# A change to a kernel

A Trainium2 kernel in raw Bass. Each change is traced through the code before it is run; then its result is given, and at the end why.

## The inputs

From the reference program:

~~~python
D_MODEL = 1024
BATCH = 1
SEQ = 512
DEPTH = 2
GRID_W = 64
CTX_LEN = 256
N_MIXERS = 4
HEAD_DIM = 64
ATTN_SCALE = HEAD_DIM ** -0.5
ROPE_THETA = 10000.0
NORM_EPS = 1e-6
Q_BLOCK = 128
N_MOD = 6
DA_HEADS = D_MODEL // (2 * HEAD_DIM)
NA_HEADS = D_MODEL // HEAD_DIM
NA_ROWS_MAX = 8
NA_COLS = 16
LRU_WIDTH = D_MODEL
LRU_BLOCK = 256
LRU_BLOCKS = LRU_WIDTH // LRU_BLOCK
LRU_CONV = 4
LRU_C = 8.0
GQA_Q_HEADS = D_MODEL // HEAD_DIM
GQA_KV_HEADS = GQA_Q_HEADS // 4
D_FF = 4 * D_MODEL
N_META = 16
BLOCK = 128
WINDOW = 128
RET_HEADS = 8
RET_QK_DIM = D_MODEL // 16
RET_V_DIM = D_MODEL // 8
ATT_Q_HEADS = 8
ATT_KV_HEADS = 2
ATT_GROUP = ATT_Q_HEADS // ATT_KV_HEADS
ATT_HEAD_DIM = D_MODEL // 16
ROPE_DIM = ATT_HEAD_DIM // 4
ROPE_THETA_2 = 500000.0
XPOS_THETA = 10000.0
D_FF_2 = 4 * D_MODEL
EPS = 1e-6
NEG_INF = -1e30
RET_QK = RET_HEADS * RET_QK_DIM
RET_V = RET_HEADS * RET_V_DIM
ATT_Q = ATT_Q_HEADS * ATT_HEAD_DIM
ATT_KV = ATT_KV_HEADS * ATT_HEAD_DIM
def setup_inputs(seed=0):
    out = dict(first_inputs(seed))
    for name, value in second_inputs(seed + 1).items():
        if name != "x":
            out[name + "_2"] = value
    return out
def setup_inputs(seed=0):
    import zlib
    import numpy as np
    out = dict(_drawn_inputs(seed))
    spreads = {}
    factors = {'norm1_g': 7.991,
     'a_q_norm_g': 8.0,
     'a_k_norm_g': 8.0,
     'a_lambda_q1': 4.96,
     'a_lambda_k1': 7.683,
     'a_lambda_q2': 4.882,
     'a_lambda_k2': 6.884,
     'a_subln_g': 3.7,
     'b_q_norm_g': 8.0,
     'b_k_norm_g': 8.0,
     'b_rpb': 23.563,
     'norm_mix_post_2': 7.536,
     'norm_ff_pre_2': 2.99,
     'norm_ff_post_2': 9.009,
     'attn_sink_2': 8.0}
    for name, (base, spread) in spreads.items():
        noise = np.random.default_rng([zlib.crc32(name.encode()), seed]).standard_normal(out[name].shape)
        drawn = base * np.exp(spread * noise) if base else spread * noise
        out[name] = jnp.asarray(drawn.astype(out[name].dtype))
    for name, factor in factors.items():
        out[name] = (out[name] * factor).astype(out[name].dtype)
    return out
~~~

## The kernel

This version passes the check below. Parts that the changes do not touch are left out, as marked.

~~~python
import itertools
from contextlib import ExitStack
import numpy as np
import concourse.bass as bass
from concourse import mybir
F32 = mybir.dt.float32
F32R = mybir.dt.float32r
ALU = mybir.AluOpType
ACT = mybir.ActivationFunctionType
AX = mybir.AxisListType.X
P = 128
D = 1024
KT = D // P
N_LAT, N_CTX, N_META = 512, 256, 16
N_ALL = N_LAT + N_CTX
N_HYB = N_META + N_LAT
# ... lines 17 to 20 left out
NEG = -1e30
LAM_INIT = 0.8 - 0.6 * float(np.exp(-0.3 * 0))
# ... lines 23 to 32 left out
N_VEC = _at
# ... lines 34 to 53 left out
    def then_inc(self, sem, value):
        return self
    def wait_ge(self, sem, value):
        return self
    def matmul(self, *a, **k):
        return self
    transpose = activation = tensor_tensor = tensor_scalar = scalar_tensor_tensor = matmul
    tensor_reduce = tensor_copy = reciprocal = memset = bn_stats = bn_aggr = dma_start = matmul
class Signals:
    def __init__(self, new):
        self.new, self.sems, self.count, self.place, self.newest = new, {}, {}, {}, {}
    def begin(self):
        self.count, self.newest = {}, {}
    def tick(self, sem, *events, by=1):
        if sem not in self.sems:
            self.sems[sem] = self.new("s_" + sem)
        self.count[sem] = self.count.get(sem, 0) + by
        here = (self.sems[sem], self.count[sem])
        self.newest[sem.split("_")[0]] = here
        for event in events:
            self.place[event] = here
        return self.sems[sem], by
    def at(self, *event):
        return self.place.get(event, (None, 0))
    def note(self, engine, *event):
        if engine in self.newest:
            self.place[event] = self.newest[engine]
# ... lines 81 to 83 left out
    def wait_ge(self, sem, value):
        if value > self.passed.get(id(sem), 0):
            self.passed[id(sem)] = value
            self.engine.wait_ge(sem, value)
# ... lines 88 to 124 left out
def run(pieces):
    for _ in pieces:
        pass
# ... lines 128 to 152 left out
def cost_T(tok, kt=KT):
# ... lines 154 to 159 left out
def program(nc, t):
    stack = ExitStack()
    with stack:
        base = nc.sbuf_base + (-nc.sbuf_base) % 64
        limit = nc.sbuf_top
        def sb(name, shape, dt, offset):
            size = int(np.prod(shape[1:])) * 4
            assert base + offset + size <= limit, (name, base + offset + size - limit)
            return nc.alloc_sbuf_tensor_at(name, shape, dt, offset=base + offset)
        CH = KT * P * 4
        N_RAW, N_SPLIT, LOOK = 3, 3, 2
# ... lines 171 to 173 left out
        o_h = o_x + KT * (N_META + N_ALL) * 4
        HB = KT * N_ALL * 4
        o_r = o_h + 2 * HB
# ... lines 177 to 183 left out
        X = sb("residual", [P, KT, N_META + N_ALL], F32, o_x)
        SCR = sb("scratch", [P, 6, N_ALL], F32, o_scr)
# ... lines 186 to 190 left out
        SHARED = con("shape_constants", t["con_shared"].shape[1])
        VEC = con("vectors", N_VEC)
        ident, perm_axial = SHARED[:, 0:128], SHARED[:, 128:256]
        col_in, col_out = SHARED[:, 256:320], SHARED[:, 320:384]
        ones, pair_ones, quarters = SHARED[:, 384:385], SHARED[:, 385:387], SHARED[:, 387:389]
        near = con("modulation_or_window_mask", 3 * P)[:, :]
        CS = near[:, 0:8 * 32]
        csp = CS.rearrange("p (k s) -> p k s", s=32)
        ROWS = [near[:, 8 * 32:8 * 32 + P], con("mod_rows", P)[:, :]]
        MOD = [con(f"mod{i}", 96) for i in range(2)]
        GS = con("gain_scale", 16)
        LOGD = con("log_decay", 32)
        LAMN = con("neg_lambda", 1)
        SUBG = con("subln_gain", 1)
# ... lines 205 to 210 left out
        SMALL = con("small", 32)
# ... lines 212 to 214 left out
        def vec(name, j=0, n=1):
            return VEC[:, VEC_COLS[name] + j:VEC_COLS[name] + j + n]
# ... lines 217 to 222 left out
        H_HI = sb("h_hi", [P, KT, N_ALL], F32R, o_h)
        H_LO = sb("h_lo", [P, KT, N_ALL], F32R, o_h + HB)
# ... lines 225 to 236 left out
        SQH = SCR[:, 4:6, :]
# ... lines 238 to 264 left out
        near_meta = near_meta[0:N_META]
        W_S = SCR[:, :, :].rearrange("p a b -> p (a b)")
        S_ = [W_S[:, 416 * i:416 * i + 416] for i in range(2)]
        P_ = [W_S[:, 832 + 416 * i:832 + 416 * i + 416] for i in range(2)]
        PT = [W_S[:, 1664 + 512 * i:1664 + 512 * i + 512] for i in range(2)]
# ... lines 270 to 275 stand in the diff
        ALL, LAT, HYBRID = Tokens(N_ALL), Tokens(N_LAT), Tokens(N_HYB)
        ROW_TILES = [(N_META + P * i, P) for i in range(4)] + [(0, N_META)]
        DIFF = [(hh, qt) for hh in range(2) for qt in range(6)]
# ... lines 279 to 295 left out
        def segments(n):
            return [(0, N_LAT, 0)] + ([(N_LAT, n, 1)] if n > N_LAT else [])
        def x_all(k, n):
            return X[:, k, N_META:N_META + n]
        def x_hyb(k):
            return X[:, k, 0:N_HYB]
        def mod(layer, v, k, s):
            j = 2 * (KT * v + k) + s
            return MOD[layer][:, j:j + 1]
# ... lines 305 to 307 left out
        order, number, split_slot, done_with, pair_of = [], {}, {}, {}, {}
        def tensor_program(e):
# ... lines 310 to 319 left out
            def take(job):
                turn[0] += 1
                assert len(taken) < 3
                while turn[0] % 3 in taken:
                    turn[0] += 1
                p = turn[0] % 3
                if holder[p] is not None:
                    e.wait_ge(*at("free", holder[p]))
                holder[p] = job
                taken.add(p)
                pair_of[job] = p
                return PAIR[p]
            def close(job):
                taken.discard(pair_of[job])
# ... lines 334 to 365 left out
            def product_N(job, key, xhi, xlo, tiles, ready):
# ... lines 367 to 372 left out
                for t_, (lo, c, to) in enumerate(tiles):
                    for k in range(KT):
# ... lines 375 to 377 left out
                        for i, (a, b) in enumerate(((h, xhi), (h, xlo), (l, xhi))):
                            m = e.matmul(view[0:c, to:to + P], b[:, k, lo:lo + c], a[:, k, :],
                                         start=(k == 0 and i == 0), stop=(k == KT - 1 and i == 2))
                    if t_ == len(tiles) - 1:
                        m.then_inc(*tick("pe_product", ("prod", job)))
# ... lines 383 to 389 stand in the diff
                    m = e.matmul(STAT[0:n, i:i + 1], SCR[:, 5, lo:lo + n], ones,
                                 start=(i == 0), stop=True, skip_group_check=True)
                m.then_inc(*tick("pe_row", ("stat", norm)))
                job = ("bc", norm)
                view = take(job)
                e.wait_ge(*at("ri", norm))
                for i, (lo, n) in enumerate(tok.tiles):
# ... lines 397 to 403 stand in the diff
                for m0 in range(m_from, m_to, 2):
                    job = ("mod", layer, m0)
                    view = take(job)
                    for i in range(2):
                        n = weight((f"w_mod{layer}", m0 + i), split=False)
                        w = raw[n % N_RAW]
                        e.wait_ge(*at("raw", n))
                        e.wait_ge(*at("cs"))
# ... lines 412 to 414 left out
                        m.then_inc(*tick("pe_mod", ("modp", layer, m0 + i)))
                        done_with[n] = ("modp", layer, m0 + i)
                        yield 0.7
                    for i in range(2):
                        e.wait_ge(*at("rows", layer, m0 + i))
                        e.matmul(view[:, 512 * i + 256:512 * i + 258], ROWS[i][:, :], quarters, start=True,
# ... lines 421 to 426 stand in the diff
                def finish(hh, kind):
                    x = QK[b][:, 2 * kind + hh, 0:tok[kind].n]
                    sq = SQH[:, (2 * hh + kind) % 2, 0:tok[kind].n]
# ... lines 430 to 585 left out
            def mlp(name, xhi, xlo, hid, tok, w1, w2, ready, side=()):
# ... lines 587 to 592 left out
                    for m in range(KT):
                        run(product_T(("w2", name, q, m), (w2, KT * q + m), hid[0], hid[1], tok,
                                      lambda k: (("mh", name, q, k), ("ml", name, q, k))))
                        next(side, None)
# ... lines 597 to 603 stand in the diff
                mlp(("mlp", layer), H_HI, H_LO, HID, tok, f"w_mlp1_{layer}", f"w_mlp2_{layer}",
                    normed(("n2", layer)), side2)
            def rotate(job, x, perm, copied):
                view = take(job)
                e.wait_ge(*copied)
                e.wait_ge(*at("tables"))
                for lo, hi, to in HYBRID.spans:
# ... lines 611 to 613 left out
            def hybrid_layer(layer):
# ... lines 615 to 700 left out
                def turn_weights(i):
# ... lines 702 to 708 left out
                    e.transpose(view[0:N_META, 384:384 + nq], Pr[:, 1:17], ident[0:nq, 0:nq]).then_inc(
# ... lines 710 to 743 left out
                note("pe", "fence", "mixo", layer, "pe")
                for m_ in range(KT):
                    run(product_T(("mixo", layer, m_), (f"w_mix_o{layer}", m_), U_HI, U_LO, HYBRID,
                                  lambda k: (("xh", layer, k), ("xl", layer, k))))
                row_statistics(("mix", layer), HYBRID)
                row_statistics(("ff", layer), HYBRID)
                note("pe", "fence", "ff", layer, "pe")
# ... lines 751 to 758 stand in the diff
            note("pe", "fence", "hybrid", "pe")
            for layer in range(2):
                hybrid_layer(layer)
            note("pe", "all", "pe")
        def scalar_program(e):
            split_to = [0]
            def split_ahead(job_weight):
                i, ahead, n = job_weight, LOOK, job_weight
                while ahead and i + 1 < len(order) and i + 1 < n + N_RAW:
                    i += 1
                    ahead -= order[i][1]
                while split_to[0] <= i and split_to[0] < len(order):
                    n = split_to[0]
                    split_to[0] += 1
                    if order[n][1]:
                        s = split_slot[n]
                        kt = source(order[n][0]).shape[1] // P
                        e.wait_ge(*at("raw", n))
                        if s >= N_SPLIT:
                            e.wait_ge(*at(*done_with[by_slot[s - N_SPLIT]]))
                        e.activation(whi[s % N_SPLIT][:, 0:kt, :], raw[n % N_RAW][:, 0:kt, :], ACT.Copy).then_inc(
                            *tick("act_split", ("hi", n)))
# ... lines 781 to 789 left out
            def view_of(job):
                return PAIR[pair_of[job]] if job in pair_of else PAIR[0]
            def fence(*name):
                note("act", "fence", *name, "act")
                for other in OTHERS:
                    e.wait_ge(*at("fence", *name, other))
            def square(norm, before, k, x, done):
                n = x.shape[-1]
                e.wait_ge(*done)
                if k == 0:
                    e.wait_ge(*at("stat", before))
                    e.activation(SCR[:, 5, 0:n], x, ACT.Square).then_inc(*tick("act_norm", ("sq", norm, 0)))
                else:
                    e.wait_ge(*(at("sum", norm, k - 1) if k > 1 else at("sum", before, KT - 1)))
                    e.activation(SCR[:, 4, 0:n], x, ACT.Square).then_inc(*tick("act_norm", ("sq", norm, k)))
            def normalise(norm, shift_of, segs, hhi):
                n = segs[-1][1]
                for k in range(KT):
                    tmp = SCR[:, k % 2, 0:n]
                    e.wait_ge(*at("nt", norm, k))
                    for a, b, s in segs:
                        if shift_of is None:
                            m = e.activation(hhi[:, k, a:b], tmp[:, a:b], ACT.Copy)
# ... lines 813 to 818 stand in the diff
                    for i in range(2):
                        if order:
                            split_ahead(number[f"w_mod{layer}", m0 + i])
                        e.wait_ge(*at("modp", layer, m0 + i))
                        e.wait_ge(*(at("modq", layer, m0 + i - 2) if m0 else at("modq", layer - 1, 46 + i)))
                        e.activation(ROWS[i][:, :], view[:, 512 * i:512 * i + P], ACT.Copy).then_inc(
                            *tick("act_mod", ("rows", layer, m0 + i)))
                        yield 0.7
                    yield 0.2
            def project_heads(layer, g, w):
# ... lines 829 to 832 left out
                for hh in range(2):
                    for kind in range(2):
# ... lines 835 to 841 left out
                        e.activation(QK[b][:, 2 * kind + hh, 0:n], view[:, 0:n], ACT.Copy,
                                     scale=vec(gains[kind])).then_inc(*tick("act_proj", ("xq", layer, g, hh, kind)))
                        e.wait_ge(*(at("hst", layer, g, hh - 1, kind) if hh else
                                    at("hst", layer, g - 1, 1, kind) if g else at("stat", ("n1", layer))))
                        e.activation(SQH[:, (2 * hh + kind) % 2, 0:n], view[:, 0:n], ACT.Square).then_inc(
# ... lines 847 to 850 left out
                for hh in range(2):
# ... lines 852 to 854 left out
                    e.activation(V[b][:, :, P * hh:P * hh + P],
                                 view_of(job)[:, 0:N_ALL].rearrange("p (j c) -> p j c", c=P), ACT.Copy).then_inc(
# ... lines 857 to 982 left out
            def mlp(name, hid, tok, w1, w2, finish, side=()):
                side = iter(side)
                n = tok.n
                for q in range(4):
                    for m in range(KT):
# ... lines 988 to 993 left out
                        e.activation(tok.sbuf(SCR[:, j, 0:n]), tok.psum(view_of(job)), ACT.Relu).then_inc(
# ... lines 995 to 997 left out
                        e.activation(hid[0][:, m, 0:n], SCR[:, 2 + j, 0:n], ACT.Copy).then_inc(
# ... lines 999 to 1001 left out
                        run(product_T((w2, KT * q + m), tok))
                        finish(q, m)
                        next(side, None)
# ... lines 1005 to 1011 stand in the diff
                fence("mlp", layer)
                def finish(q, m):
                    if q == 3 and layer == 0:
                        square(("n1", 1), ("n2", 0), m, x_all(m, tok.n), at("xm", layer, q, m))
                mlp(("mlp", layer), HID, tok, f"w_mlp1_{layer}", f"w_mlp2_{layer}", finish, side2)
            def hybrid_layer(layer):
# ... lines 1018 to 1020 left out
                def ret_project(g):
                    b = g % 2
                    for kind, dst, sc in ((0, RQ, SCALE), (1, RK, 1.0)):
# ... lines 1024 to 1028 left out
                        e.activation(HYBRID.sbuf(dst[:, b, :]), HYBRID.psum(view_of(job)), ACT.Copy, scale=sc).then_inc(
                            *tick("act_proj", ("rx", layer, g, kind), ("free", job)))
                    for hh in range(2):
# ... lines 1032 to 1037 left out
                        e.activation(RV[b][0:N_META, 4, cols], view_of(job)[0:N_META, 512:640], ACT.Copy).then_inc(
# ... lines 1039 to 1147 left out
                for m_ in range(KT):
                    e.activation(OR_HI[:, m_, :], OR[:, m_, :], ACT.Copy).then_inc(*tick("act_split", ("rh", layer, m_)))
                for m_ in range(4):
                    e.activation(OA_HI[:, m_, :], OA[:, m_, :], ACT.Copy).then_inc(*tick("act_split", ("ah", layer, m_)))
                for m_ in range(KT):
                    j = m_ % 2
                    for part, gate, wo, kt in ((0, 30 + m_, (f"w_ret_o{layer}", m_), KT),
# ... lines 1155 to 1160 left out
                        e.activation(HYBRID.sbuf(TMP[:, 2 * part + j, :]), HYBRID.psum(view_of(job)),
                                     ACT.Sigmoid).then_inc(*tick("act_mix", ("gsig", layer, m_, part), ("free", job)))
                        run(product_T(wo, HYBRID, kt))
                fence("mixo", layer)
                for k in range(KT):
                    e.activation(U_HI[:, k, :], OR[:, k, :], ACT.Copy).then_inc(*tick("act_split", ("xh", layer, k)))
                for m_ in range(KT):
# ... lines 1168 to 1170 left out
                    e.activation(HYBRID.sbuf(MO[:, m_, :]), HYBRID.psum(view_of(job)), ACT.Copy).then_inc(
# ... lines 1172 to 1178 left out
                def finish(q, m):
                    if q == 0:
                        job = ("w2", ("ffn", layer), q, m)
                        e.wait_ge(*at("prod", job))
                        e.activation(HYBRID.sbuf(OR[:, m, :]), HYBRID.psum(view_of(job)), ACT.Copy).then_inc(
                            *tick("act_mlp", ("ffx", layer, 0, m), ("free", job)))
                    if q == 3:
                        square(("post", layer), ("ff", layer), m, OR[:, m, :], at("ffx", layer, 3, m))
                mlp(("ffn", layer), HYB_HID, HYBRID, f"w_ff1_{layer}", f"w_ff2_{layer}", finish)
# ... lines 1188 to 1213 stand in the diff
        NORMS = [("n1", 0), ("n2", 0), ("n1", 1), ("n2", 1)]
        NORMS += [(name, i) for i in range(2) for name in ("pre", "mix", "ff", "post")]
        norm_before = dict(zip(NORMS, [("none", 0)] + NORMS))
        def vector_program(e):
            split_to = [0]
            def split_ahead(n):
                i, ahead, last = n, LOOK, n + N_RAW
                while ahead and i + 1 < len(order) and i + 1 < last:
                    i += 1
                    ahead -= order[i][1]
                while split_to[0] <= i and split_to[0] < len(order):
                    n = split_to[0]
                    split_to[0] += 1
                    if order[n][1]:
                        s = split_slot[n] % N_SPLIT
                        kt = source(order[n][0]).shape[1] // P
                        e.wait_ge(*at("hi", n))
                        e.tensor_tensor(wlo[s][:, 0:kt, :], raw[n % N_RAW][:, 0:kt, :],
                                        whi[s][:, 0:kt, :].bitcast(F32), ALU.subtract).then_inc(
                            *tick("dve_split", ("lo", n)))
# ... lines 1234 to 1239 left out
            def view_of(job):
                return PAIR[pair_of[job]]
            def fence(*name):
                note("dve", "fence", *name, "dve")
                for other in OTHERS:
                    e.wait_ge(*at("fence", *name, other))
            def mean_square(norm, tok):
                tiles = len(tok.tiles)
                last = tok.tiles[-1][1]
                full = tiles if last == P else tiles - 1
                e.wait_ge(*at("cs0"))
                e.wait_ge(*at("stat", norm))
                e.wait_ge(*at("ri", norm_before[norm]))
                m = e.tensor_scalar(RS[:, 0:full], STAT[:, 0:full], 1.0 / D, EPS, ALU.mult, ALU.add)
                if full < tiles:
                    m = e.tensor_scalar(RS[0:last, full:tiles], STAT[0:last, full:tiles], 1.0 / D, EPS,
                                        ALU.mult, ALU.add)
                m.then_inc(*tick("dve_norm", ("rs", norm), ("free", ("stat", norm))))
            def normalise(norm, x_of, gain_of, shift_of, segs, hhi, hlo):
                n = segs[-1][1]
                view = view_of(("bc", norm))
                def low(k):
                    tmp = SCR[:, k % 2, 0:n]
                    if shift_of is None and k % 2:
                        return
                    e.wait_ge(*at("hh", norm, k))
                    for a, b, s in segs:
                        if shift_of is None:
                            m = e.tensor_tensor(hlo[:, k, a:b], tmp[:, a:b], hhi[:, k, a:b].bitcast(F32), ALU.subtract)
                        else:
                            m = e.scalar_tensor_tensor(
                                out=hlo[:, k, a:b], in0=tmp[:, a:b], scalar=shift_of(k, s),
                                in1=hhi[:, k, a:b].bitcast(F32), op0=ALU.add, op1=ALU.subtract)
                    m.then_inc(*tick("dve_norm", ("hl", norm, k)))
                e.wait_ge(*at("bc", norm))
                for k in range(KT):
                    tmp = SCR[:, k % 2, 0:n]
                    if k > 1:
                        e.wait_ge(*at("hl", norm, k - 2))
# ... lines 1279 to 1282 left out
                    m.then_inc(*tick("dve_norm", ("nt", norm, k), ("free", ("bc", norm))))
# ... lines 1284 to 1286 left out
            def modulation(layer, m_from, m_to):
                for m0 in range(m_from, m_to, 2):
                    view = view_of(("mod", layer, m0))
                    for i in range(2):
                        split_ahead(number[f"w_mod{layer}", m0 + i])
                        yield 0.7
                    for i in range(2):
                        m, c = m0 + i, 512 * i + 256
                        e.wait_ge(*at("modq", layer, m))
                        e.tensor_scalar(MOD[layer][:, 2 * m:2 * m + 2], view[:, c:c + 2],
# ... lines 1297 to 1302 stand in the diff
                e.wait_ge(*at("modd", layer, KT * (v + 1) - 1))
                e.wait_ge(*at("nt", norm_before[norm], KT - 1))
                for s in range(2):
                    m = e.scalar_tensor_tensor(out=gs[:, :, s], in0=sc[:, :, s], scalar=1.0,
                                               in1=vec(gain, KT * layer, KT), op0=ALU.add, op1=ALU.mult)
                m.then_inc(*tick("dve_norm", ("gs", norm)))
                e.wait_ge(*at("gs", norm))
            def norm_layer(layer, norm, gain, v_shift, v_scale, n):
                gain_scale(layer, norm, gain, v_scale)
                mean_square(norm, Tokens(n))
                normalise(norm, lambda k: x_all(k, n), lambda k, s: GS[:, 2 * k + s:2 * k + s + 1],
                          lambda k, s: mod(layer, v_shift, k, s), segments(n), H_HI, H_LO)
            def add_residual(layer, v, k, job, n, event, earlier):
                view = view_of(job)
                e.wait_ge(*at("prod", job))
                e.wait_ge(*at("modd", layer, 47))
# ... lines 1319 to 1322 left out
                m.then_inc(*tick("dve_norm", event, ("free", job)))
            def project_heads(layer, g, w):
# ... lines 1325 to 1328 left out
                def finish(hh, kind):
                    if layer == 0:
# ... lines 1331 to 1335 left out
                        e.tensor_tensor(r1, view_of(job)[:, 0:N_LAT], AXS, ALU.mult).then_inc(
# ... lines 1337 to 1339 left out
                        e.tensor_tensor(xl, r1, r2, ALU.add).then_inc(*tick("dve_proj", ("xr", layer, g, hh, kind)))
# ... lines 1341 to 1486 left out
            def mlp(name, hid, tok, w1, w2, finish, side=()):
                side = iter(side)
                n = tok.n
                for q in range(4):
                    for m in range(KT):
# ... lines 1492 to 1497 left out
                        e.tensor_tensor(SCR[:, 2 + j, 0:n], SCR[:, j, 0:n], SCR[:, j, 0:n], ALU.mult).then_inc(
                            *tick("dve_mlp", ("msq", name, q, m)))
                        e.wait_ge(*at("mh", name, q, m))
                        e.tensor_tensor(hid[1][:, m, 0:n], SCR[:, 2 + j, 0:n], hid[0][:, m, 0:n].bitcast(F32),
                                        ALU.subtract).then_inc(*tick("dve_mlp", ("ml", name, q, m)))
                        next(side, None)
                    for m in range(KT):
                        run(product_T((w2, KT * q + m), tok))
                        finish(q, m)
                        next(side, None)
# ... lines 1508 to 1514 stand in the diff
                name = ("mlp", layer)
                def finish(q, m):
                    add_residual(layer, 5, m, ("w2", name, q, m), n, ("xm", layer, q, m),
                                 at("xm", layer, q - 1, m))
                mlp(name, HID, q_tokens(layer), f"w_mlp1_{layer}", f"w_mlp2_{layer}", finish, side2)
            def rotate(x, job, sin, j, earlier, cos_part, event):
# ... lines 1521 to 1524 left out
                e.tensor_tensor(HYBRID.sbuf(r1), HYBRID.psum(view_of(job)), HYBRID.sbuf(sin), ALU.mult).then_inc(
# ... lines 1526 to 1528 left out
                e.tensor_tensor(x, r1, r2, ALU.add).then_inc(*tick("dve_proj", event))
            def post_norm(norm, y, gain):
                mean_square(norm, HYBRID)
                view = view_of(("bc", norm))
                e.wait_ge(*at("bc", norm))
                for k in range(KT):
# ... lines 1535 to 1537 left out
                    e.scalar_tensor_tensor(out=tmp, in0=y[:, k, :], scalar=gain(k), in1=view[:, 0:N_HYB],
                                           op0=ALU.mult, op1=ALU.mult).then_inc(
                        *tick("dve_norm", ("pt", norm, k), ("free", ("bc", norm))))
                    e.wait_ge(*at("pt", norm, k))
                    e.tensor_tensor(x_hyb(k), x_hyb(k), tmp, ALU.add).then_inc(*tick("dve_norm", ("px", norm, k)))
            def hybrid_layer(layer):
# ... lines 1544 to 1685 left out
                for m_ in range(4):
                    e.wait_ge(*at("ah", layer, m_))
                    e.tensor_tensor(OA_LO[:, m_, :], OA[:, m_, :], OA_HI[:, m_, :].bitcast(F32),
                                    ALU.subtract).then_inc(*tick("dve_split", ("al", layer, m_)))
                for m_ in range(KT):
                    j = m_ % 2
                    for part, gate, wo, kt in ((0, 30 + m_, (f"w_ret_o{layer}", m_), KT),
# ... lines 1693 to 1699 left out
                        e.tensor_tensor(HYBRID.sbuf(s_), HYBRID.psum(view_of(job)), HYBRID.sbuf(s_), ALU.mult).then_inc(
                            *tick("dve_mix", ("gated", layer, m_, part), ("free", job)))
                    e.wait_ge(*at("gated", layer, m_, 1))
                    e.tensor_tensor(OR[:, m_, :], TMP[:, j, :], TMP[:, 2 + j, :], ALU.add).then_inc(
                        *tick("dve_mix", ("mixed", layer, m_)))
                fence("mixo", layer)
                for k in range(KT):
                    e.wait_ge(*at("xh", layer, k))
                    e.tensor_tensor(U_LO[:, k, :], OR[:, k, :], U_HI[:, k, :].bitcast(F32), ALU.subtract).then_inc(
# ... lines 1709 to 1716 left out
                def finish(q, m):
                    if q:
# ... lines 1719 to 1721 left out
                        e.tensor_tensor(HYBRID.sbuf(OR[:, m, :]), HYBRID.psum(view_of(job)), HYBRID.sbuf(OR[:, m, :]),
                                        ALU.add).then_inc(*tick("dve_mlp", ("ffx", layer, q, m), ("free", job)))
                mlp(("ffn", layer), HYB_HID, HYBRID, f"w_ff1_{layer}", f"w_ff2_{layer}", finish)
                post_norm(("post", layer), OR, lambda k: vec("ff_post", KT * layer + k))
            e.memset(RS[:, :], 1.0)
            e.memset(MV[:, :], 1.0)
            e.memset(HS[:, :], 1.0)
# ... lines 1729 to 1751 stand in the diff
            fence("hybrid")
            for layer in range(2):
                hybrid_layer(layer)
            note("dve", "all", "dve")
        def pool_program(e):
            def fence(*name):
                note("pool", "fence", *name, "pool")
                for other in OTHERS:
                    e.wait_ge(*at("fence", *name, other))
            def add_square(norm, k, n):
                if k:
                    e.wait_ge(*at("sq", norm, k))
                    e.wait_ge(*at("sum", norm, k - 1))
                    e.tensor_tensor(SCR[:, 5, 0:n], SCR[:, 5, 0:n], SCR[:, 4, 0:n], ALU.add).then_inc(
                        *tick("pool_norm", ("sum", norm, k)))
            def inverse_rms(norm, tok):
# ... lines 1768 to 1770 left out
                e.wait_ge(*at("bc", norm_before[norm]))
                e.tensor_tensor(RI[:, 0:tiles], RS[:, 0:tiles], EXPO[:, 0:tiles], ALU.pow).then_inc(
                    *tick("pool_norm", ("ri", norm)))
            def normalise_odd(norm):
                for k in range(1, KT, 2):
                    e.wait_ge(*at("hh", norm, k))
                    e.tensor_tensor(U_LO[:, k, :], SCR[:, 1, 0:N_HYB], U_HI[:, k, :].bitcast(F32),
                                    ALU.subtract).then_inc(*tick("pool_norm", ("hl", norm, k)))
            def modulation(m_from, m_to):
                for m0 in range(m_from, m_to, 2):
                    yield 0.7
                    yield 0.7
                    yield 0.2
# ... lines 1784 to 1888 left out
            def hybrid_layer(layer):
# ... lines 1890 to 1925 left out
                def win_project(*tiles):
                    for i in tiles:
# ... lines 1928 to 1932 left out
                        e.tensor_tensor(TMP[:, 2 + i % 2, :], x, tab(2), ALU.mult).then_inc(
# ... lines 1934 to 1944 left out
                def score(i):
# ... lines 1946 to 1949 left out
                    e.tensor_copy(S_[i % 2][0:nq, 0:1], vec("sink", 8 * layer + 2 * pr + sub)[0:nq]).then_inc(
# ... lines 1951 to 1960 left out
                for k in range(KT):
                    add_square(("ff", layer), k, N_HYB)
# ... lines 1963 to 1965 left out
                for m_ in range(KT):
                    add_square(("post", layer), m_, N_HYB)
                inverse_rms(("post", layer), HYBRID)
# ... lines 1969 to 1983 stand in the diff
            fence("hybrid")
            e.dma_start(near, t["con_near"]).then_inc(*tick("dma_table", by=16))
            e.dma_start(TAB[:, :], t["con_hybrid"]).then_inc(*tick("dma_table", ("tables",), by=16))
            for k in range(KT):
                add_square(("pre", 0), k, N_HYB)
            for layer in range(2):
# ... lines 1990 to 1996 stand in the diff
                    e.wait_ge(*at("hi", n - N_RAW))
                    e.wait_ge(*at("lo", n - N_RAW))
                elif n >= N_RAW:
                    e.wait_ge(*at(*done_with[n - N_RAW]))
                e.dma_start(raw[n % N_RAW][:, 0:kt, :].rearrange("p k c -> p (k c)"), src).then_inc(
                    *tick(f"dma_raw{n % N_RAW}", ("raw", n), by=16))
            for engine in OTHERS:
                e.wait_ge(*at("all", engine))
            e.dma_start(t["out"], X[:, :, N_META:N_META + N_LAT]).then_inc(*tick("dma_out", ("stored",), by=16))
# ... lines 2006 to 2041 left out
def shape_constants():
# ... lines 2043 to 2062 left out
    quarters = (i[:, None] % 32 == np.arange(2)[None, :]).astype(f)
    shared = np.concatenate([np.eye(P, dtype=f), axial, inside, (1 - inside) * f(NEG),
                             ones, pair_ones, quarters], axis=1).astype(f)
    tok = np.arange(N_LAT)
# ... lines 2067 to 2083 left out
def layout(a):
# ... lines 2085 to 2088 left out
    rows = lambda x: np.ascontiguousarray(x.reshape(-1, KT, P).transpose(2, 1, 0))
# ... lines 2090 to 2127 left out
~~~

## The check

Each version is built for the chip and then run in the instruction-level simulator with its race detector on. The run must end, and the outputs must be finite and agree with the reference within bounds. A version can fail by a data race, a semaphore race, a deadlock, NaN or inf, wrong values, a read of memory that it has not written, or a refusal by the build. The simulator fills memory that was never written with NaN and refuses most reads of bytes that still belong to an earlier tile.

## Change 1, to the kernel above

~~~diff
--- before.py
+++ after.py
@@ -270,6 +270,9 @@
         QUERY_PAD = W_S[:, 2688:2944].rearrange("p (s c) -> p s c", s=2)
         def tab(j):
             return TAB[:, N_HYB * j:N_HYB * (j + 1)]
+        FIRST = [sb("first_weight0", [P, KT, P], F32, o_h + 2 * HB - CH)]
+        FIRST += [sb(f"first_weight{i}", [P, KT, P], F32, o_r + (i - 1) * CH) for i in range(1, 2 * KT)]
+        FIRST_ROWS = [SCR[:, 1 + i, 0:2 * P] for i in range(2)]
         signals = Signals(lambda name: stack.enter_context(nc.semaphore(name)))
         tick, at, note = signals.tick, signals.at, signals.note
         OTHERS = ("pe", "act", "dve", "pool")
@@ -383,7 +386,7 @@
                         done_with[n] = ("prod", job)
                     yield 24 * 2 * P * COL
                 close(job)
-            def row_statistics(norm, tok):
+            def row_statistics(norm, tok, held=False):
                 e.wait_ge(*at("sum", norm, KT - 1))
                 stat_bank(("stat", norm))
                 for i, (lo, n) in enumerate(tok.tiles):
@@ -397,7 +400,8 @@
                     m = e.matmul(view[:, lo:lo + n], spread(RI[0:n, i:i + 1], P), ident[0:n, 0:n],
                                  start=True, stop=True)
                 m.then_inc(*tick("pe_row", ("bc", norm)))
-                close(job)
+                if not held:
+                    close(job)
             def normed(norm):
                 return lambda k: (("hh", norm, k), ("hl", norm, k))
             def modulation(layer, m_from, m_to):
@@ -421,6 +425,36 @@
                                  stop=True).then_inc(*tick("pe_mod", ("modq", layer, m0 + i)))
                     close(job)
                     yield 0.2
+            def first_norm():
+                norm = ("n1", 0)
+                def rows(k):
+                    job = ("mod0", k)
+                    view = take(job)
+                    e.wait_ge(*at("first", k))
+                    e.wait_ge(*at("cs"))
+                    for i in range(2):
+                        for c in range(KT):
+                            m = e.matmul(view[32 * (c % 4):32 * (c % 4) + 32, P * i:P * i + P], csp[:, c, :],
+                                         FIRST[2 * k + i][:, c, :], start=(c < 4), stop=(c >= 4))
+                    m.then_inc(*tick("pe_mod", ("modp0", k)))
+                    return view
+                def columns_of(k, view):
+                    e.wait_ge(*at("shared"))
+                    e.wait_ge(*at("rows0", k))
+                    for i in range(2):
+                        m = e.matmul(view[:, 512 + 2 * i:514 + 2 * i], FIRST_ROWS[k % 2][:, P * i:P * i + P], quarters,
+                                     start=True, stop=True)
+                    m.then_inc(*tick("pe_mod", ("modq0", k)))
+                    close(("mod0", k))
+                view = rows(0)
+                for k in range(KT):
+                    behind = view
+                    if k + 1 < KT:
+                        view = rows(k + 1)
+                    if k == 1:
+                        row_statistics(norm, ALL, True)
+                    columns_of(k, behind)
+                close(("bc", norm))
             def project_heads(layer, g, w, ready):
                 tok = {0: q_tokens(layer), 1: ALL}
                 b = g % 2
@@ -597,7 +631,10 @@
                 run(side)
             def diffusion_layer(layer, side1, side2):
                 tok = q_tokens(layer)
-                row_statistics(("n1", layer), ALL)
+                if layer == 0:
+                    first_norm()
+                else:
+                    row_statistics(("n1", layer), ALL)
                 attention_layer(layer, side1)
                 row_statistics(("n2", layer), tok)
                 note("pe", "fence", "mlp", layer, "pe")
@@ -751,8 +788,6 @@
                 mlp(("ffn", layer), U_HI, U_LO, HYB_HID, HYBRID, f"w_ff1_{layer}", f"w_ff2_{layer}",
                     normed(("ff", layer)))
                 row_statistics(("post", layer), HYBRID)
-            run(modulation(0, 0, 2 * KT))
-            note("pe", "fence", "begin", "pe")
             diffusion_layer(0, modulation(0, 2 * KT, 6 * KT), modulation(1, 0, 6 * KT))
             note("pe", "fence", "next", "pe")
             diffusion_layer(1, (), ())
@@ -813,6 +848,34 @@
                         else:
                             m = e.activation(hhi[:, k, a:b], tmp[:, a:b], ACT.Identity, bias=shift_of(k, s))
                     m.then_inc(*tick("act_norm", ("hh", norm, k)))
+            def first_norm():
+                norm = ("n1", 0)
+                e.wait_ge(*at("x"))
+                e.wait_ge(*at("ctx"))
+                for k in range(KT):
+                    if k > 2:
+                        e.wait_ge(*at("sum", norm, k - 2))
+                    to = SCR[:, 3 + k % 2, :] if k else SCR[:, 5, :]
+                    e.activation(to, x_all(k, N_ALL), ACT.Square).then_inc(*tick("act_norm", ("sq", norm, k)))
+                e.wait_ge(*at("lam2"))
+                e.activation(SMALL[:, 2:4], SMALL[:, 0:2], ACT.Exp).then_inc(*tick("act_begin", ("lam3",)))
+                e.activation(LOGD[:, :], vec("decay", 0, 32), ACT.Exp).then_inc(*tick("act_begin", ("decay",)))
+                def high(k):
+                    e.wait_ge(*at("nt", norm, k))
+                    for a, b, s in segments(N_ALL):
+                        m = e.activation(H_HI[:, k, a:b], SCR[:, k % 2 * 4, a:b], ACT.Identity, bias=mod(0, 0, k, s))
+                    m.then_inc(*tick("act_norm", ("hh", norm, k)))
+                for k in range(KT):
+                    e.wait_ge(*at("modp0", k))
+                    if k > 1:
+                        e.wait_ge(*at("modq0", k - 2))
+                    e.activation(FIRST_ROWS[k % 2], view_of(("mod0", k))[:, 0:2 * P], ACT.Copy).then_inc(
+                        *tick("act_mod", ("rows0", k)))
+                    if k == 3 and order:
+                        split_ahead(0)
+                    if k:
+                        high(k - 1)
+                high(KT - 1)
             def modulation(layer, m_from, m_to):
                 for m0 in range(m_from, m_to, 2):
                     view = view_of(("mod", layer, m0))
@@ -1005,7 +1068,10 @@
                 run(side)
             def diffusion_layer(layer, side1, side2):
                 tok = q_tokens(layer)
-                normalise(("n1", layer), lambda k, s: mod(layer, 0, k, s), segments(N_ALL), H_HI)
+                if layer == 0:
+                    first_norm()
+                else:
+                    normalise(("n1", layer), lambda k, s: mod(layer, 0, k, s), segments(N_ALL), H_HI)
                 attention_layer(layer, side1)
                 e.wait_ge(*at("fence", "mlp", layer, "pe"))
                 normalise(("n2", layer), lambda k, s: mod(layer, 3, k, s), segments(tok.n), H_HI)
@@ -1188,26 +1254,17 @@
                 if layer == 0:
                     for k in range(KT):
                         square(("pre", 1), ("post", 0), k, x_hyb(k), at("px", ("post", 0), k))
-            if order:
-                split_ahead(0)
             for s, v in enumerate(("c", "c_ctx")):
-                e.wait_ge(*at("in"))
+                e.wait_ge(*at("vec"))
                 e.wait_ge(*at("cs0"))
                 m = e.activation(csp[:, :, s], vec(v, 0, 8), ACT.Silu)
             m.then_inc(*tick("act_begin", ("cs",)))
-            e.activation(LOGD[:, :], vec("decay", 0, 32), ACT.Exp).then_inc(*tick("act_begin", ("decay",)))
-            e.wait_ge(*at("lam2"))
-            e.activation(SMALL[:, 2:4], SMALL[:, 0:2], ACT.Exp).then_inc(*tick("act_begin", ("lam3",)))
-            for k in range(KT):
-                square(("n1", 0), ("none", 0), k, x_all(k, N_ALL), at("in"))
-            run(modulation(0, 0, 2 * KT))
-            fence("begin")
             diffusion_layer(0, modulation(0, 2 * KT, 6 * KT), modulation(1, 0, 6 * KT))
             fence("next")
             diffusion_layer(1, (), ())
             fence("hybrid")
             for k in range(KT):
-                square(("pre", 0), ("n2", 1), k, x_hyb(k), (None, 0))
+                square(("pre", 0), ("n2", 1), k, x_hyb(k), at("meta"))
             for layer in range(2):
                 hybrid_layer(layer)
             note("act", "all", "act")
@@ -1297,6 +1354,56 @@
                                         vec("b_mod", 48 * layer + m), None, ALU.add).then_inc(
                             *tick("dve_mod", ("modd", layer, m), ("free", ("mod", layer, m0))))
                     yield 0.2
+            def first_norm():
+                norm = ("n1", 0)
+                for k in range(1, KT):
+                    e.wait_ge(*at("sq", norm, k))
+                    e.wait_ge(*at("sum", norm, k - 1))
+                    e.tensor_tensor(SCR[:, 5, :], SCR[:, 5, :], SCR[:, 3 + k % 2, :], ALU.add).then_inc(
+                        *tick("dve_norm", ("sum", norm, k)))
+                mean_square(norm, ALL)
+                e.wait_ge(*at("lam3"))
+                e.tensor_tensor(SMALL[:, 4:5], SMALL[:, 3:4], SMALL[:, 2:3], ALU.subtract).then_inc(
+                    *tick("dve_begin", ("lam4",)))
+                e.wait_ge(*at("lam4"))
+                e.tensor_scalar(LAMN[:, :], SMALL[:, 4:5], LAM_INIT, None, ALU.subtract)
+                e.wait_ge(*at("decay"))
+                e.tensor_scalar(LOGD[:, :], LOGD[:, :], -1.0, None, ALU.mult)
+                e.tensor_scalar(SUBG[:, :], vec("subln"), 1.0 - LAM_INIT, None, ALU.mult).then_inc(
+                    *tick("dve_begin", ("subg",), ("logd",)))
+                e.wait_ge(*at("subg"))
+                view = view_of(("bc", norm))
+                ms = MOD[0][:, 0:4 * KT].rearrange("p (v k s) -> p v k s", v=2, s=2)
+                bias = vec("b_mod", 0, 2 * KT).rearrange("p (v k) -> p v k", v=2)
+                def low(k):
+                    e.wait_ge(*at("hh", norm, k))
+                    for a, b, s in segments(N_ALL):
+                        m = e.scalar_tensor_tensor(
+                            out=H_LO[:, k, a:b], in0=SCR[:, k % 2 * 4, a:b], scalar=mod(0, 0, k, s),
+                            in1=H_HI[:, k, a:b].bitcast(F32), op0=ALU.add, op1=ALU.subtract)
+                    m.then_inc(*tick("dve_norm", ("hl", norm, k)))
+                for k in range(KT):
+                    e.wait_ge(*at("modq0", k))
+                    e.tensor_tensor(ms[:, :, k, :], view_of(("mod0", k))[:, 512:516].rearrange("p (v s) -> p v s", v=2),
+                                    bias[:, :, k:k + 1].to_broadcast([P, 2, 2]), ALU.add).then_inc(
+                        *tick("dve_mod", ("modd", 0, k), ("free", ("mod0", k))))
+                    e.wait_ge(*at("modd", 0, k))
+                    e.tensor_scalar(GS[:, 2 * k:2 * k + 2], ms[:, 1, k, :], 1.0, vec("norm1", k), ALU.add,
+                                    ALU.mult).then_inc(*tick("dve_mod", ("gs0", k)))
+                    e.wait_ge(*at("gs0", k))
+                    e.wait_ge(*at("bc", norm))
+                    if k > 1:
+                        e.wait_ge(*at("hl", norm, k - 2))
+                    for a, b, s in segments(N_ALL):
+                        m = e.scalar_tensor_tensor(
+                            out=SCR[:, k % 2 * 4, a:b], in0=x_all(k, N_ALL)[:, a:b],
+                            scalar=GS[:, 2 * k + s:2 * k + s + 1], in1=view[:, a:b], op0=ALU.mult, op1=ALU.mult)
+                    m.then_inc(*tick("dve_norm", ("nt", norm, k), ("free", ("bc", norm))))
+                    if k == 3:
+                        split_ahead(0)
+                    if k:
+                        low(k - 1)
+                low(KT - 1)
             def gain_scale(layer, norm, gain, v):
                 gs = GS[:, :].rearrange("p (k s) -> p k s", s=2)
                 sc = MOD[layer][:, 2 * KT * v:2 * KT * (v + 1)].rearrange("p (k s) -> p k s", s=2)
@@ -1508,7 +1615,10 @@
                 run(side)
             def diffusion_layer(layer, side1, side2):
                 n = q_tokens(layer).n
-                norm_layer(layer, ("n1", layer), "norm1", 0, 1, N_ALL)
+                if layer == 0:
+                    first_norm()
+                else:
+                    norm_layer(layer, ("n1", layer), "norm1", 0, 1, N_ALL)
                 attention_layer(layer, side1)
                 norm_layer(layer, ("n2", layer), "norm2", 3, 4, n)
                 fence("mlp", layer)
@@ -1729,23 +1839,10 @@
             e.memset(CS[:, :], 0.0).then_inc(*tick("dve_begin", ("cs0",)))
             lam = SCR[:, 0, 0:256].rearrange("p (a c) -> p a c", a=4)
             both = SCR[:, 1, 0:128].rearrange("p (a c) -> p a c", a=2)
-            split_ahead(0)
-            e.wait_ge(*at("in"))
+            e.wait_ge(*at("lambdas"))
             e.tensor_tensor(both, lam[:, 0::2, :], lam[:, 1::2, :], ALU.mult).then_inc(*tick("dve_begin", ("lam1",)))
             e.wait_ge(*at("lam1"))
             e.tensor_reduce(SMALL[:, 0:2], both, AX, ALU.add).then_inc(*tick("dve_begin", ("lam2",)))
-            e.wait_ge(*at("decay"))
-            e.tensor_scalar(LOGD[:, :], LOGD[:, :], -1.0, None, ALU.mult).then_inc(*tick("dve_begin", ("logd",)))
-            e.wait_ge(*at("lam3"))
-            e.tensor_tensor(SMALL[:, 4:5], SMALL[:, 3:4], SMALL[:, 2:3], ALU.subtract).then_inc(
-                *tick("dve_begin", ("lam4",)))
-            e.wait_ge(*at("lam4"))
-            e.tensor_scalar(LAMN[:, :], SMALL[:, 4:5], LAM_INIT, None, ALU.subtract)
-            e.tensor_scalar(SUBG[:, :], vec("subln"), 1.0 - LAM_INIT, None, ALU.mult).then_inc(
-                *tick("dve_begin", ("subg",)))
-            e.wait_ge(*at("subg"))
-            run(modulation(0, 0, 2 * KT))
-            fence("begin")
             diffusion_layer(0, modulation(0, 2 * KT, 6 * KT), modulation(1, 0, 6 * KT))
             fence("next")
             diffusion_layer(1, (), ())
@@ -1969,15 +2066,11 @@
                 if layer == 0:
                     for k in range(KT):
                         add_square(("pre", 1), k, N_HYB)
-            for dst, name in ((SHARED[:, :], "con_shared"), (VEC[:, :], "vec"), (SCR[:, 0, 0:256], "lambdas"),
-                              (X[:, :, 0:N_META], "meta"), (X[:, :, N_META:N_META + N_LAT], "x"),
-                              (X[:, :, N_META + N_LAT:], "ctx")):
-                e.dma_start(dst, t[name]).then_inc(*tick("dma_in", ("in",), by=16))
+            e.dma_start(SHARED[:, :], t["con_shared"]).then_inc(*tick("dma_shared", ("shared",), by=16))
+            e.dma_start(SCR[:, 0, 0:256], t["lambdas"]).then_inc(*tick("dma_lambdas", ("lambdas",), by=16))
+            e.dma_start(X[:, :, 0:N_META], t["meta"]).then_inc(*tick("dma_meta", ("meta",), by=16))
             e.memset(EXPO[:, :], -0.5).then_inc(*tick("pool_norm", ("expo",)))
             e.dma_start(LCL[:, 0:1024], t["con_axial"]).then_inc(*tick("dma_table", ("axial",), by=16))
-            for k in range(KT):
-                add_square(("n1", 0), k, N_ALL)
-            fence("begin")
             diffusion_layer(0, modulation(2 * KT, 6 * KT))
             fence("next")
             diffusion_layer(1, ())
@@ -1990,7 +2083,18 @@
                 hybrid_layer(layer)
             note("pool", "all", "pool")
         def sync_program(e):
+            e.dma_start(VEC[:, :], t["vec"]).then_inc(*tick("dma_vec", ("vec",), by=16))
+            e.dma_start(X[:, :, N_META:N_META + N_LAT], t["x"]).then_inc(*tick("dma_x", ("x",), by=16))
+            e.dma_start(X[:, :, N_META + N_LAT:], t["ctx"]).then_inc(*tick("dma_ctx", ("ctx",), by=16))
+            def first_weights(*ks):
+                for k in ks:
+                    for i in range(2):
+                        e.dma_start(FIRST[2 * k + i][:, :, :].rearrange("p k c -> p (k c)"),
+                                    t["w_mod0"][KT * i + k]).then_inc(*tick(f"dma_first{k}", ("first", k), by=16))
+            first_weights(0, 1, 2, 3)
             for n, (key, split) in enumerate(order):
+                if n == N_RAW:
+                    first_weights(4, 5, 6, 7)
                 src = source(key)
                 kt = src.shape[1] // P
                 if n >= N_RAW and order[n - N_RAW][1]:
~~~

### Trace

**1. The diff in order.**
- Adds 16 buffers `FIRST` (4096 bytes per partition each): one on the tail of `H_LO`, 15 from `o_r`. `FIRST_ROWS` are `SCR` planes 1 and 2, columns 0:256.
- PE: `row_statistics` gains `held`; `first_norm` (rows, columns, statistics at k=1) replaces `modulation(0, 0, 16)` and the "begin" note.
- ACT: `first_norm` does squares into planes 5/4/3, lambda and decay exps, row copies, H_HI. Silu now waits `vec`; `pre` squares wait `meta`.
- DVE: `first_norm` does the sums (formerly Pool), mean square, lambdas, MOD, GS, tmp in planes 0/4, H_LO.
- Pool: three input DMAs, each with its own semaphore; no n1/0 sums, no fence.
- Sync: `vec`, `x`, `ctx`, then first weights 0-3; weights 4-7 at n == 3.

**2. Input waits.** The old `in` wait covered six DMAs.
- ACT waits `vec` before Silu, and `x` and `ctx` before the squares.
- DVE waits only `lambdas`, then `("sq", norm, 1)`. ACT posts that after its `vec`, `x` and `ctx` waits, so DVE's reads of VEC and X follow them.
- PE reads `quarters`, `ones` and `ident`: `e.wait_ge(*at("shared"))` in `columns_of(0)` comes before the statistics at k=1.
- The meta columns are first squared at `pre` 0, now with `at("meta")`; DVE's later reads follow those squares through `sum`, `stat` and `bc`.

**3. Squares.** k=0 goes to plane 5, 1 to plane 4, 2 to plane 3, 3 to plane 4 after `sum 1`, 7 to plane 4 after `sum 5`. The event `sum 0` was never ticked, so `at` gives (None, 0), and `value > passed` skips it. DVE sum k waits `sq k` and `sum k-1`. PE waits `sum 7`, found by event name on `dve_norm`. The planes agree on both engines.

**4. Does plane 4 as tmp collide?** `nt 1` writes plane 4. DVE's last read there was sum 7, proven finished by the `stat` wait in `mean_square`. `nt k` waits `hl k-2`, and `low(k-2)` itself waited `hh k-2`, so both readers are past. At the end, ACT's `SQH` square writes plane 4 in `project_heads`, whose printed extra wait is only `stat`. Could it beat `low(7)`? That square reads the product of H_HI and H_LO over all k. The product's readiness is `hh`/`hl`, k=7 included. The wait before ACT's read of it lies in lines left out, but the read needs it.

**5. Planes 0, 1, 2.** `both` lies in plane 1; ACT waits `lam2` before `rows0 0` overwrites it. `lam` in plane 0 is read before `lam1`, which DVE waited, and `nt 0` follows. Row buffer reuse at k=2 waits `modq0 0`, and at k=7 `modq0 5`. Closed.

**6. PSUM pairs.** Assuming turn starts at 0: rows 0 takes pair 1, rows 1 pair 2; columns 0 closes pair 1; rows 2 takes pair 0; `bc` takes pair 1 with two already taken, so `assert len(taken) < 3` holds. Rows 3 takes 2, rows 4 takes 0, rows 5 skips 1 and takes 2, rows 6 takes 0, rows 7 takes 2. Two remain taken at every later `take`. `bc` closes after the last columns; its `free` resolves to `nt 7`.

**7. A cycle at `bc`?** Its `take` waits `free (mod0, 0)`, i.e. `modd 0`. DVE reaches that after `mean_square`, which needs `stat`; PE incremented `stat` before the `take`. DVE also needs `modq0 0`, posted at k=0, and `lam3` and `decay`, which ACT does before its row loop. No cycle. Pool's `ri` needs `rs`, given by DVE before `modd 0`; the Pool call is in lines left out.

**8. Later trips.** Rows 3 wait `modd 1`: DVE needs `modq0 1`, hence `rows0 1`, which ACT issues before `high(0)`. `high(0)` needs `nt 0`, hence `bc`, already issued. Rows 5 wait `modd 3`, whose `modq0 3` was posted at k=3. At k=3 ACT splits after `rows0 3`, and DVE splits after `nt 3`, waiting `hi`. ACT needs only raw 0-2 there, with slots below N_SPLIT. Weights 4-7 are issued at n == 3 before any slot wait. The last trip, k=7, ends with `high(7)` and `low(7)`. Nothing circles.

**9. Matmul groups.** Rows: for each i, c=0..3 start one quadrant each, c=4..7 add to them. For i=1 `start` clears bits over the bank's quadrants, but columns 0:128 are complete and keep their data, as the Trainium skill's PSUM page describes. Columns: 512:514 and then 514:516 sit in the pair's second bank, each a single matmul. ACT reads bank 0 after `modp0`; PE writes bank 1 only after `rows0`; DVE reads after `modq0`. No two engines share a bank there.

**10. Values.** Weight `KT * i + k` gives shift (i=0) and scale (i=1). `ms` addresses 16v+2k+s, equal to `mod`'s 2(8v+k)+s. The bias [P,2,1] broadcasts to [P,2,2]. GS is (scale+1)*norm1. ACT reads MOD after `nt k`, which follows DVE's own `modd k` wait. DVE reads one PSUM input per instruction, and its outputs are in SBUF.

**11. Weight buffers.** Each `dma_first{k}` gets 16+16 and is awaited at 32, the full count. `FIRST[0]` covers H_LO k=7 and 1024 bytes of k=6; those writes follow `modq0`, long after rows 0. The 15 others span 61440 bytes from `o_r`. Attention writes there need products issued after PE's last FIRST read. Whether `LCL`, filled early by the axial DMA, lies in that span stands in lines left out, as does the end bound.

**12. Removed events.** `modulation(0, 16, ...)` asks for `modq 0, 14`, never ticked now: no wait, and ROWS had no earlier user. `gain_scale` for n2 uses `modd 39` and `nt 7`, both present. LOGD, LAMN and SUBG are written before DVE's `subg` wait. The dropped fence also held Pool; EXPO has its `expo` event, whose wait would sit in lines left out.

**13. Weighing.** No printed line fails. The riskiest new access is plane 4 as tmp beside `SQH`, closed by the product's dependence on `hl 7`. Leftover doubt is the hidden layout at `o_r` and the unseen `expo` wait. The forecast is a pass.

Verdict before the run: it passes the check (chance of passing: 80 in 100).

### Result

The version passed the check. It also gave the right result on a Trainium2 chip.

## Why change 1 passed

A near version deadlocked:

~~~text
DeadlockException: Deadlock detected!
simulate(): machine quiescent with 20 timeline(s) still parked — deadlock:
  core 0 I-260: parked on SemWait { wait: SyncWait { sync_type: semaphore, id: 115, ant_name: Some("s_dve_norm"), wait_mode: sem_ge_imm, wait_value: Some(22), wait_reg: None }, receive_overhead_ns: 12 }
  core 0 I-30225: parked on SemWait { wait: SyncWait { sync_type: semaphore, id: 100, ant_name: Some("s_pe_mod"), wait_mode: sem_ge_imm, wait_value: Some(10), wait_reg: None }, receive_overhead_ns: 8 }
[cut]
~~~

From that version to this one:

~~~diff
--- before.py
+++ after.py
@@ -387,5 +387,5 @@
                     yield 24 * 2 * P * COL
                 close(job)
-            def row_statistics(norm, tok):
+            def row_statistics(norm, tok, held=False):
                 e.wait_ge(*at("sum", norm, KT - 1))
                 stat_bank(("stat", norm))
@@ -401,5 +401,6 @@
                                  start=True, stop=True)
                 m.then_inc(*tick("pe_row", ("bc", norm)))
-                close(job)
+                if not held:
+                    close(job)
             def normed(norm):
                 return lambda k: (("hh", norm, k), ("hl", norm, k))
@@ -452,6 +453,7 @@
                         view = rows(k + 1)
                     if k == 1:
-                        row_statistics(norm, ALL)
+                        row_statistics(norm, ALL, True)
                     columns_of(k, behind)
+                close(("bc", norm))
             def project_heads(layer, g, w, ready):
                 tok = {0: q_tokens(layer), 1: ALL}
~~~

The easiest place to break was the `("bc", norm)` pair, which DVE reads for every `nt` while PE keeps taking pairs for `rows(k + 1)`. Its `("free", ("bc", norm))` event is ticked in the k loop, so its last place is `nt 7`.

Without the hold, `row_statistics` closes the pair at k=1. The rotation gives rows 0 to 4 pairs 1, 2, 0, 2, 0 (counting from 0), and `bc` pair 1. Rows 5, taken at k=4, then land on pair 1 and run `e.wait_ge(*at("free", holder[p]))`, a wait for `nt 7`.

The message fits by count. On `s_dve_norm`, seven sums and `rs` make 8, and `nt 7` is 22. On `s_pe_mod`, `modp0 5` is 10, which is ACT's next wait. PE waits for `nt 7`; DVE cannot reach it, because it needs later `modq0` events that PE has not issued. Which parked instruction belongs to which engine is likely, not printed.

`if not held:` and the late `close(("bc", norm))` keep pair 1 in `taken`, so `while turn[0] % 3 in taken` moves rows 5 to pair 2, whose wait is `modd 3`. Three pairs suffice: `bc`, `behind` and the new rows. The rule comes from the code; the counts confirm it.

The trace in hindsight. Steps 6 to 8 decided it: step 6 has "rows 5 skips 1 and takes 2" and `bc` closing after the last columns, and step 8 traces that wait to `modd 3`. Recounted, both hold, and the near version's counts of 22 and 10 agree with them.

Step 6 assumed the starting turn; the argument does not change if the three pairs are rotated. Step 13 ranked plane 4 as riskier than the held pair, yet the pair was examined and closed.

Steps 4, 7, 11 and 12 leaned on left-out lines: the wait before the `SQH` square, Pool's `ri`, the layout at `o_r`, and the `expo` wait. The pass shows no fault there in the simulator, and the chip run gave the right result.

To carry over. When a rotating buffer is read across a loop that also takes buffers from the same rotation, check which later take meets it and whether its free event depends on work after that take. Count with the event's last tick, since `at("free", ...)` resolves to that.
